# A change to a kernel

A Trainium2 kernel in raw Bass for eight cores. Each change is traced through the code before it is run; then its result is given, and at the end why.

## The inputs

From the reference program:

~~~python
D_MODEL = 1024
BATCH = 1
SEQ = 1024
DEPTH = 1
CHUNK = 64
MEM_LEN = 256
Q_BLOCK = 128
FOX_HEADS = 8
FOX_HEAD_DIM = 64
FOX_WIDTH = FOX_HEADS * FOX_HEAD_DIM
FORGET_BIAS = 2.0
SSM_GROUP = 16
SSM_WIDTH = 512
SSM_GROUPS = SSM_WIDTH // SSM_GROUP
SSM_STATE = 64
DT_MIN = 1e-3
DT_MAX = 1e-1
CA_HEADS = 8
CA_HEAD_DIM = 64
CA_WIDTH = CA_HEADS * CA_HEAD_DIM
CA_LEFT_CHUNKS = 8
CA_BAND = (CA_LEFT_CHUNKS + 1) * CHUNK
REL_MIN = -(CHUNK - 1)
REL_MAX = 4 * CHUNK
N_REL = REL_MAX - REL_MIN + 1
N_BRANCH = 3
XA_HEADS = 4
XA_HEAD_DIM = D_MODEL // XA_HEADS
D_FF = 2816
CONV_WIDTH = 3
DN_ALPHA = (2 * DEPTH) ** 0.25
DN_BETA = (8 * DEPTH) ** -0.25
LN_EPS = 1e-5
NEG_INF = -1e30
_SPLITS = (FOX_WIDTH, FOX_WIDTH, FOX_WIDTH, FOX_HEADS, SSM_WIDTH,
           CA_WIDTH, CA_WIDTH, CA_WIDTH, D_MODEL, D_MODEL, D_MODEL)
N_IN = sum(_SPLITS)
kernel_name = "hybrid_fox_s5_chunkattn_deepnorm"
~~~

The reference program's inputs, by name, type and shape, before any split over the cores:

~~~text
x: float32 [1, 1024, 1024]
mem: float32 [1, 256, 1024]
w_in: float32 [1, 1024, 6664]
b_in: float32 [1, 6664]
ssm_lambda_re: float32 [1, 32, 64]
ssm_lambda_im: float32 [1, 32, 64]
ssm_log_dt: float32 [1, 32]
ssm_b_re: float32 [1, 32, 64, 16]
ssm_b_im: float32 [1, 32, 64, 16]
ssm_c_re: float32 [1, 32, 16, 64]
ssm_c_im: float32 [1, 32, 16, 64]
ssm_d: float32 [1, 512]
ca_rel_bias: float32 [1, 8, 320]
w_fox_o: float32 [1, 512, 1024]
w_ssm_glu: float32 [1, 512, 2048]
w_ca_o: float32 [1, 512, 1024]
w_o: float32 [1, 1024, 1024]
xa_wq: float32 [1, 1024, 1024]
xa_wkv: float32 [1, 1024, 2048]
xa_wo: float32 [1, 1024, 1024]
ffn_w_up: float32 [1, 1024, 5632]
ffn_conv_w: float32 [1, 3, 2816]
ffn_conv_b: float32 [1, 2816]
ffn_w_down: float32 [1, 2816, 1024]
ln_g: float32 [1, 3, 1024]
ln_b: float32 [1, 3, 1024]
~~~

## The kernel

This version passes the check below. Parts that the changes do not touch are left out, as marked.

~~~python
from contextlib import ExitStack
import concourse.bass as bass
from concourse import mybir
F32 = mybir.dt.float32
F32R = mybir.dt.float32r
BF16 = mybir.dt.bfloat16
ALU = mybir.AluOpType
ACT = mybir.ActivationFunctionType
AXX = mybir.AxisListType.X
CORES = 8
P = 128
D = 1024
S = 1024
KD = D // P
HALF = 512
HD = 64
HEADS = 8
PAIRS = HEADS // 2
QN = S // CORES
HALO = 2
OWN = QN + HALO
NX = S + HALO
PRIOR = NX - OWN
NPB = PRIOR // P
K0 = HALO
CA0 = NX - OWN - 8 * 64 - 64 + HALO
CAK = NX - CA0
CAQ = 640
CAH = 576
MEM = 256
XH_HEADS = 4
# ... lines 32 to 37 left out
LOWEST = -3.0e38
# ... lines 39 to 43 left out
ST = 16
# ... lines 45 to 47 left out
STAGES = (("su", 2), ("fk", 2), ("fv", 2), ("ck", 2), ("cv", 2), ("fq", 2), ("cq", 2), ("gs", 4),
# ... lines 49 to 58 left out
PAIR_LIST = []
for _name, _count in STAGES[5:]:
    if _name in ("glu", "foxo", "cao"):
        PAIR_LIST += [(_name, j, [2 * SLOT0[_name] + j]) for j in range(2 * _count)]
    elif _name == "down":
# ... lines 64 to 67 left out
PAIR0 = {}
for _m, (_name, _j, _) in enumerate(PAIR_LIST):
    PAIR0.setdefault(_name, _m)
PAIR_PIECE = {m: pcs for m, (_, _, pcs) in enumerate(PAIR_LIST)}
STAGE_PAIRS = {n: [m for m, (s, _, _) in enumerate(PAIR_LIST) if s == n] for n, _ in STAGES[5:]}
# ... lines 73 to 83 stand in the diff
    return place, gate
HOME, HOME_GATE = homes()
def pair_bank(m):
# ... lines 87 to 92 stand in the diff
PAIR_BANK = [pair_bank(m) for m in range(len(PAIR_LIST))]
PAIR_BEFORE = [max((k for k in range(m) if PAIR_BANK[k] == PAIR_BANK[m]), default=None)
               for m in range(len(PAIR_LIST))]
ACT_EMPTIES = ("fq", "cq", "gs", "gate", "km", "vm", "vl", "xq")
# ... lines 97 to 103 stand in the diff
BLOCKS += [(1, "u", 1, b) for b in range(NPB)]
OUTER = 6
OWN0, U1 = NPB, NPB + 4
SU_BLOCKS = len(BLOCKS)
# ... lines 108 to 116 left out
for _j, (_s, _, _, _) in enumerate(BLOCKS):
    FIRST.setdefault(_s, _j)
N_BLOCKS = len(BLOCKS)
SPLIT_AFTER = {FIRST.get(_s + 1, N_BLOCKS) - 1: _s for _s in range(1, NA)}
SPLIT_AFTER[U1 + 2] = 0
def block_bank(j):
    return j if j < OUTER else (j - OUTER) % 4
# ... lines 124 to 130 stand in the diff
G_AFTER = {}
for _t, _b in enumerate([1, 1, 2, 2, 3, 3] + [4, 4, 5, 6, 7, 8, 9, 10, 10, 11]):
    G_AFTER.setdefault(FIRST[SLOT0["fk"] + 1] + _b, []).append(_t)
assert FIRST[SLOT0["fv"]] == FIRST[SLOT0["fk"] + 1] + 4
# ... lines 135 to 150 stand in the diff
def unit_width(u):
    kind, h = UNITS[u]
    return S if kind == "fox" else CAH if h < 0 else CAQ
def turns(u):
    kind, h = UNITS[u]
    if kind == "fox":
        cols = [(P * b, b) for b in range(8)]
    elif h < 0:
        cols = [(0, 0)] + [(64 + P * b, b + 1) for b in range(4)]
    else:
        cols = [(P * b, b) for b in range(5)]
    return [cols[:4], cols[4:]]
def hybrid_layer(nc, xT, x_own, memT, w_slots, w_ff, b_ff, b_cols, su_bias, valid_u, valid_k, fox_halo_mask,
                 ca_mask, ca_halo_mask, halo_on, g_row, b_row, back_count, lam_re, lam_im, log_dt, b_re, b_im, c_re, c_im,
                 ssm_d, rel, rel_halo, conv, ln_cols, cum_scratch, out):
    with ExitStack() as ctx:
        sem = lambda name: ctx.enter_context(nc.semaphore(name))
        base, KB = 16512, 1024
        def at(name, kb, cols, dt=F32):
            return nc.alloc_sbuf_tensor_at(name, [P, cols], dt, offset=base + int(kb * KB))
        XH, XL = at("XH", 0, KD * NX, F32R), at("XL", 32.25, KD * NX, F32R)
        WH, WL = at("WH", 80.5, RING * PC, F32R), at("WL", 96.5, RING * PC, F32R)
        KTF, VF = at("KTF", 112.5, PAIRS * S), at("VF", 128.5, 8 * HALF)
        KTC, VC = at("KTC", 144.5, PAIRS * CAK), at("VC", 155.5, 6 * HALF)
# ... lines 175 to 189 left out
        IDN, ONES = at("IDN", 184, P), at("ONES", 184.5, P)
        IDB, CMB = at("IDB", 185, P, BF16), at("CMB", 185.25, P, BF16)
        BC, WARM = at("BC", 185.5, 52), at("WARM", 185.71875, 1)
        CONV, LNC = at("CONV", 185.75, FF_TILES * 4), at("LNC", 186.125, 4 * KD)
        DC = at("DC", 186.375, 8)
        MX = at("MX", 186.5, 8)
        UOWN = at("UOWN", 186.5625, PAIRS * OWN)
# ... lines 197 to 201 left out
        VK8 = at("VK8", 203.25, S)
        VROW, SUB = at("VROW", 203.25, PRIOR), at("SUB", 191.25, HALF)
        VROWR, SUBH, SUBL = at("VROWR", 161, PRIOR, F32R), at("SUBH", 193.25, HALF, F32R), at("SUBL", 164.5, HALF, F32R)
        BACKN = at("BACKN", 167, P)
        WFF = at("WFF", 207.25, 64)
        T4, YG = at("T4", 199.25, 4 * OWN), at("YG", 201.3125, 4 * OWN)
        P4, HH = at("P4", 203.375, 4 * OWN), at("HH", 205.4375, 4 * OWN)
# ... lines 209 to 224 stand in the diff
        MRAW = at("MRAW", 197, KD * MEM)
        KM, VM = at("KM", 157.5, KD * MEM), at("VM", 16, 2 * D)
        QX, OXP = at("QX", 24.25, KD * OWN), at("OXP", 28.5, KD * OWN)
        SX, PTX = at("SX", 57, XH_HEADS * MEM), at("PTX", 39, 2 * 2 * OWN)
        MXX = at("MXX", 56, 4 * (XH_HEADS + 1))
        SXH, HTX = at("SXH", 41.25, MEM), at("HTX", 42.25, 2 * 8)
        QBX = at("QBX", 42.5, 64)
# ... lines 232 to 238 left out
        PS = ctx.enter_context(nc.psum_tensor("PS", [P, 8 * HALF], F32))
        bank = lambda b: PS[:, b * HALF:(b + 1) * HALF]
# ... lines 241 to 247 left out
        ktf, ktc, vf, vc = v3(KTF, PAIRS, S), v3(KTC, PAIRS, CAK), v3(VF, 8, HALF), v3(VC, 6, HALF)
        pt = v4(PT, 2, 8, OWN)
# ... lines 250 to 260 left out
        params, wff_loaded, sub_loaded = sem("params_loaded"), sem("ff_weights_loaded"), sem("su_bias_loaded")
        sub_hi, sub_lo = sem("su_bias_hi"), sem("su_bias_lo")
        xraw = [sem(f"x_loaded{k}") for k in range(KD)]
        x_hi, x_lo, wff_hi, wff_lo = sem("x_hi"), sem("x_lo"), sem("ff_hi"), sem("ff_lo")
        raw = [sem(f"w_loaded{b}") for b in range(len(RAWS))]
        w0_hi, w0_lo, w_hi, w_lo = sem("w_first_hi"), sem("w_first_lo"), sem("w_hi"), sem("w_lo")
        rates, ff_lo = sem("rates_loaded"), sem("forget_remainders")
        pair_done, pr_act, pr_dve = sem("pair_done"), sem("pair_emptied_by_act"), sem("pair_emptied_by_dve")
        pool_set, wff_clear, consts = sem("pool_set"), sem("ff_weights_cleared"), sem("consts_built")
        su, sa = sem("setup_dve"), sem("setup_act")
        ff_done, cum_out = sem("forget_logits_done"), sem("cum_stored")
        blk_done, blk_free = sem("block_done"), sem("block_copied")
        bt_turned, bt_copied = sem("bt_turned"), sem("bt_copied")
        mags, tt_ready, tt_turned, tj_copied = (sem("magnitudes"), sem("table_ready"), sem("table_turned"),
                                                sem("table_copied"))
        g_done, g_mult, g_used, h0 = sem("g_done"), sem("g_mult"), sem("g_used"), sem("start_state")
        bu, turned, yadd, scanned, back, h_ready, ch, y_done = (
            sem("scan_" + n) for n in ("bu", "turned", "yadd", "scanned", "back", "state", "ch", "y_done"))
        xres_loaded = sem("own_x_loaded")
        qbd_ready = sem("q_halo_ready")
# ... lines 281 to 288 stand in the diff
            "turned", "t_copied", "halo_cols", "pv", "o_copied"))
        ffs, ffa, cum_ready, b_ready = (sem("forget_logs"), sem("forget_softplus"), sem("cum_ready"),
                                        sem("b_matrices"))
        y_act = sem("ssm_gelu")
        merged, mem_loaded = sem("merged"), sem("mem_loaded")
        dv = sem("dve_chain")
        lns = [{n: sem(f"ln{k}_{n}") for n in ("mean", "centred", "squared", "var", "veps", "sqrt", "rstd",
                                               "normed0", "normed", "scaled0",
                                               "scaled", "masked")} for k in range(2)]
        ln3 = {n: sem("ln3_" + n) for n in ("params", "turned", "copied", "stats", "step", "sqrt", "ready",
                                              "normed", "scaled", "shifted")}
        xa = {n: sem("xa_" + n) for n in ("q_halo", "s", "max", "nmax", "exp", "rsum", "p", "t", "copied",
                                          "halo_cols", "pv", "out")}
        conv_step, gelu_done = sem("conv_step"), sem("gelu_done")
        out_stored = sem("out_stored")
# ... lines 304 to 306 left out
        def split_hi(act, q):
# ... lines 308 to 312 left out
            act.activation(wh(q), raw_piece(q), ACT.Copy).then_inc(w_hi, 1)
# ... lines 314 to 320 left out
        def emptied(m):
            return (pr_act if PAIR_LIST[m][0] in ACT_EMPTIES else pr_dve), emptied_count(m)
# ... lines 323 to 330 left out
        def pe_pair(pe, m, x, ready=None):
# ... lines 332 to 335 left out
            for f in range(2):
                for k in range(nk):
# ... lines 338 to 340 left out
                    c0 = k % 4 * 256 + f * P
# ... lines 342 to 369 left out
        def pe_own(pe, j):
# ... lines 371 to 374 left out
            for k in range(KD):
                w = raw_piece(2 * s + k // 4)
                c0 = k % 4 * 256 + a % 2 * P
# ... lines 378 to 407 left out
        def act_block(act, j):
            s, kind, a, b = BLOCKS[j]
            src = bank(block_bank(j))
# ... lines 411 to 414 left out
            else:
                dst, n, scale, col = {"o": (uown[:, a, :], OWN, 1.0, "su"),
# ... lines 417 to 469 left out
        def dve_scan(dve, k):
# ... lines 471 to 501 left out
            if k >= SCAN_LAG and (k - SCAN_LAG) % 4 == 3:
                i = (k - SCAN_LAG) // 4
                dve.wait_ge(ch, 4 * i + 4)
                dve.scalar_tensor_tensor(uown[:, i, :], uown[:, i, :], DC[:, i:i + 1],
                                         bank(7)[:, 0:OWN], ALU.mult,
                                         ALU.add).then_inc(y_done, 1)
        def pool_scan(pool, k):
# ... lines 509 to 516 left out
            if k:
# ... lines 518 to 521 left out
                if j >= 2:
                    pool.wait_ge(ch, j - 1)
                pool.tensor_tensor(HH[:, h:h + OWN], p4(0), p4(1), ALU.subtract)
# ... lines 525 to 659 stand in the diff
                mm = pe.matmul(dst[:, 0:w], ONES[:, :], src[:, k, :], start=(k == 0), stop=(k == KD - 1))
            mm.then_inc(done, 1)
        halves_of = lambda h: slice(4 * h, 4 * h + 4)
# ... lines 663 to 730 left out
        km, vm = v3(KM, KD, MEM), v3(VM, 2, D)
# ... lines 732 to 748 left out
            dve.tensor_scalar(x_col(r, 1, u), x_col(r, 0, u), -1.0, None, ALU.mult).then_inc(xa["nmax"], 1)
        def act_x_exp(act, u):
            r = x_rows(u)
            act.wait_ge(xa["nmax"], u + 1)
            act.activation(x_prob(u)[r, :], bank(X_BANK[u])[r, 0:MEM], ACT.Exp, bias=x_col(r, 1, u),
                           accum_out=x_col(r, 2, u)).then_inc(xa["exp"], 1)
# ... lines 755 to 770 left out
        def act_x_turn(act, u):
            src = bank(XT_BANK[u % 2])[:, 0:2 * P].rearrange("p (b q) -> p b q", q=P)
# ... lines 773 to 831 left out
            dve.tensor_scalar(stat(2), stat(1), LN_EPS, None, ALU.add).then_inc(ln3["step"], 1)
# ... lines 833 to 859 left out
        def _(sp_):
# ... lines 861 to 879 left out
            for k in range(KD):
                sp_.dma_start(XRAW[:, k * NX:(k + 1) * NX], xT[k]).then_inc(xraw[k], 16)
                c0 = k * 256
# ... lines 883 to 891 left out
        def _(pool):
# ... lines 893 to 898 left out
            pool.memset(CT[:, :], 0.0).then_inc(pool_set, 1)
            pool.wait_ge(pool_set, 1)
# ... lines 901 to 911 left out
            assert len(small) == N_SMALL
            pool.wait_ge(xraw[X_AHEAD], 32)
            for dst, src in small:
                pool.dma_start(dst, src).then_inc(params, 16)
            pool.wait_ge(cum_ready, 1)
            pool.dma_start(cum_scratch, FFE[0:8, :]).then_inc(cum_out, 16)
            for k in range(ST + 1):
                pool_scan(pool, k)
# ... lines 920 to 970 stand in the diff
                cp = pool.tensor_copy(QBX[:, 8 * c + c // 2:8 * c + c // 2 + 5:4], qx[:, c, 0:HALO])
            cp.then_inc(xa["q_halo"], 1)
            for h in range(XH_HEADS):
                pool.wait_ge(xa["copied"], 1)
                if h >= 2:
                    pool.wait_ge(xa["pv"], h - 1)
                src = HTX[:, :].rearrange("p (b q h) -> p b q h", q=HALO, h=XH_HEADS)
                pool.tensor_copy(ptx[:, h % 2, :, 0:HALO], src[:, :, :, h]).then_inc(xa["halo_cols"], 1)
            pool.wait_ge(xa["s"], XH_HEADS + 1)
            for dst, src in ((GROW, g_row), (BROW, b_row)):
                pool.dma_start(dst[:, :], src.partition_broadcast(P)).then_inc(ln3["params"], 16)
# ... lines 982 to 984 left out
        def _(act):
            act.dma_start(WFF[:, :], w_ff).then_inc(wff_loaded, 16)
            for dst, src in ((SP[:, 0:16], lam_re), (SP[:, 16:32], lam_im), (SP[:, 32:48], log_dt)):
                act.dma_start(dst, src).then_inc(rates, 16)
# ... lines 989 to 992 left out
            act.activation(wf[:, :, 0:8], v3(WFF, KD, 8), ACT.Copy).then_inc(wff_hi, 1)
            for k in range(KD):
                act.wait_ge(xraw[k], 32)
                act.activation(xh[:, k, :], XRAW[:, k * NX:(k + 1) * NX], ACT.Copy).then_inc(x_hi, 1)
                act.activation(w0_slice(wh, k), w0_slice(raw_piece, k), ACT.Copy).then_inc(w0_hi, 1)
                if k == 0:
                    act.wait_ge(rates, 48)
                    act.activation(spv(4), spv(2), ACT.Exp).then_inc(sa, 1)
                elif k == 1:
                    act.wait_ge(su, EXP_STEP)
                    act.activation(spv(6), spv(5), ACT.Exp).then_inc(sa, 1)
# ... lines 1004 to 1023 left out
            act.activation(FFE[0:8, :], FFE[0:8, :], ACT.Exp, scale=-1.0).then_inc(ffa, 1)
            act.wait_ge(ffa, 1)
            act.activation(FFE[0:8, :], FFE[0:8, :], ACT.Ln, bias=DC[0:8, 5:6]).then_inc(ffa, 1)
            def copy_bt():
                for c in range(2):
                    act.wait_ge(bt_turned, c + 1)
                    act.activation(BT[:, c * HALF:(c + 1) * HALF], bank(6 + c), ACT.Copy).then_inc(bt_copied, 1)
            def copy_table(n):
                g = TABLE_GROUPS - 1 - n
                act.wait_ge(tt_turned, n + 1)
                act.activation(TJ[:, g * HALF:(g + 1) * HALF], bank(4 + n % 4), ACT.Copy).then_inc(tj_copied, 1)
# ... lines 1035 to 1046 left out
            act.wait_ge(y_done, PAIRS)
            act.activation(UOWN[:, :], UOWN[:, :], ACT.Gelu_apprx_tanh).then_inc(y_act, 1)
            def after_pair(m):
                stage, j, _ = PAIR_LIST[m]
                two = slice(2 * j, 2 * j + 2)
                if stage not in ACT_EMPTIES and stage != "glu":
                    return
# ... lines 1054 to 1059 stand in the diff
                                            bias=BC[:, c:c + 1])
                    cp.then_inc(pr_act, 1)
                elif stage in ("gs", "gate"):
                    for f in range(2):
                        t = gate_tile(m) + f
                        c = B_COL["gate"] + t
                        cp = act.activation(gates[:, t, :], ps[:, f, :], ACT.Tanh, bias=BC[:, c:c + 1], scale=0.5)
                    cp.then_inc(pr_act, 1)
                elif stage == "glu":
                    act.activation(tg[:, j % 2, 0, :], ps[:, 1, :], ACT.Tanh, scale=0.5).then_inc(glu_sig, 1)
                elif stage == "km":
                    act.activation(km[:, two, :], ps, ACT.Copy, scale=0.0625).then_inc(pr_act, 1)
                elif stage == "xq":
                    act.activation(qx[:, two, :], ps, ACT.Copy).then_inc(pr_act, 1)
                else:
                    c = j + (len(STAGE_PAIRS["vm"]) if stage == "vl" else 0)
                    act.activation(vm[:, :, c * 256:(c + 1) * 256], ps, ACT.Copy).then_inc(pr_act, 1)
            for m in STAGE_PAIRS["fq"] + STAGE_PAIRS["cq"]:
# ... lines 1078 to 1092 stand in the diff
                if j == 0:
                    act_ln_begin(act, 0, rt, sq, OWN)
                elif j == 1:
                    act_ln_sqrt(act, 0, OWN)
                    act_ln_scale(act, 0, rt, xf, OWN)
            for m in STAGE_PAIRS["xq"]:
                after_pair(m)
# ... lines 1100 to 1120 left out
        def _(pe):
# ... lines 1122 to 1159 left out
            def filler(m):
                stage = PAIR_LIST[m][0]
                if stage == "glu":
                    pe.wait_ge(y_act, 1)
                    pe_pair(pe, m, uown)
                elif stage == "foxo":
                    pe.wait_ge(o_copied, PAIRS)
                    pe_pair(pe, m, of)
                elif stage == "cao":
                    pe.wait_ge(o_copied, 2 * PAIRS)
                    pe_pair(pe, m, oc)
                else:
                    pe_pair(pe, m, xres)
            pe.wait_ge(blk_free, N_BLOCKS)
# ... lines 1174 to 1188 stand in the diff
                dst = pair_out(m, 256)
                wait_banks(pe, m)
                wait_loaded(pe, m)
                for f in range(2):
                    for k in range(KD):
                        w = raw_piece(PAIR_PIECE[m][k // 4])[:, k % 4 * 256:(k % 4 + 1) * 256]
                        fs = slice(f * P, (f + 1) * P)
                        a, b = (w[:, fs], mraw[:, k, :]) if PAIR_LIST[m][0] == "km" else (mraw[:, k, fs], w)
                        mm = pe.matmul(dst[:, f, :], a, b, start=(k == 0), stop=(k == KD - 1))
                mm.then_inc(pair_done, 1)
            pe.wait_ge(mem_loaded, 16)
            for m in STAGE_PAIRS["km"]:
                memory_pair(m)
            for m in STAGE_PAIRS["wo"]:
# ... lines 1203 to 1211 left out
            pe.wait_ge(*emptied(PAIR0["xq"] + 3))
# ... lines 1213 to 1231 left out
        def _(dve):
# ... lines 1233 to 1383 left out
            def start_state():
# ... lines 1385 to 1389 left out
                last = lambda c: vt[:, :, c, P - 1:P].to_broadcast([P, ST, NPB])
# ... lines 1391 to 1432 left out
            def after_pair(m):
                stage, j, _ = PAIR_LIST[m]
                two = slice(2 * j, 2 * j + 2)
                if stage in ACT_EMPTIES:
                    return
                if stage == "down":
                    dve_down(dve, m)
                    return
                ps = pair_out(m)
                wait_pair(dve, m)
                if stage == "glu":
                    g, t = gates[:, 8 + j, :], tg[:, j % 2, 0, :]
                    dve.wait_ge(glu_sig, j + 1)
                    if j == 0:
                        dve.wait_ge(*emptied(STAGE_PAIRS["gs"][-1]))
                    STT(tg[:, j % 2, 1, :], t, 1.0, ps[:, 0, :], ALU.add, ALU.mult).then_inc(pr_dve, 1)
                    dve.wait_ge(*emptied(m))
                    chain(STT(g, g, 1.0, tg[:, j % 2, 1, :], ALU.add, ALU.mult))
                elif stage == "foxo":
                    g = gates[:, two, :]
                    if j == 0:
                        dve.wait_ge(*emptied(STAGE_PAIRS["gate"][-1]))
                    STT(g, g, 1.0, ps, ALU.add, ALU.mult).then_inc(pr_dve, 1)
                    dve.wait_ge(*emptied(m))
                    chain(STT(g, gates[:, 8 + 2 * j:10 + 2 * j, :], 0.5, g, ALU.mult, ALU.add))
                elif stage == "cao":
                    g = gates[:, 16 + 2 * j:18 + 2 * j, :]
                    STT(g, g, 1.0, ps, ALU.add, ALU.mult).then_inc(pr_dve, 1)
                    dve.wait_ge(*emptied(m))
                    TT(mgd[:, two, :], g, gates[:, two, :], ALU.add).then_inc(merged, 1)
                elif stage == "wo":
                    STT(rt[:, two, :], xres[:, two, :], DOUBLED * ALPHA, ps, ALU.mult, ALU.add).then_inc(pr_dve, 1)
                else:
                    STT(rt[:, two, :], xf[:, two, :], ALPHA, ps, ALU.mult, ALU.add).then_inc(pr_dve, 1)
            def halo_queries(kind, q):
                dve.wait_ge(*emptied(PAIR0["fq" if kind == "fox" else "cq"] + 1))
# ... lines 1469 to 1490 stand in the diff
            for j, m in enumerate(STAGE_PAIRS["vm"]):
                after_pair(m)
                if j == 0:
                    dve_ln_begin(dve, 0, rt, OWN)
                elif j == 1:
                    dve_ln_end(dve, 0, rt, xf, OWN, chain)
            for m in STAGE_PAIRS["xq"]:
                after_pair(m)
# ... lines 1499 to 1502 left out
            for m in STAGE_PAIRS["xo"]:
# ... lines 1504 to 1507 left out
            for i, m in enumerate(STAGE_PAIRS["up"]):
# ... lines 1509 to 1522 left out
                TT(hp[:, i, :], GL[:, i % 2 * QN:(i % 2 + 1) * QN], ps[:, 1, HALO:OWN], ALU.mult).then_inc(pr_dve, 1)
# ... lines 1524 to 1526 left out
def kernel(**inputs):
# ... lines 1528 to 1534 left out
    part = {n: (w_in[:, a:b], b_in[a:b]) for n, a, b in
            zip(("fq", "fk", "fv", "ff", "su", "cq", "ck", "cv", "gate"), cuts, cuts[1:])}
    def piece(w, k, c):
        rows = w[k * P:(k + 4) * P, c]
# ... lines 1539 to 1541 left out
    glu, up, dn, kv = g["w_ssm_glu"][0], g["ffn_w_up"][0], g["ffn_w_down"][0], g["xa_wkv"][0]
# ... lines 1543 to 1550 left out
        elif name in ("gs", "gate"):
            pieces += [piece(mats["gate"], k, span(j + (4 if name == "gs" or j >= 4 else 0)))
                       for j in range(count) for k in (0, 4)]
        elif name in ("foxo", "cao"):
# ... lines 1555 to 1590 left out
    for c in range(CORES):
        first = QN * (c + 1) - NX
# ... lines 1593 to 1608 left out
    args = {k[3:]: nc.dram_tensor(k, a.shape, mybir.dt.from_np(a.dtype), kind="ExternalInput").ap()
            for k, a in maps[0].items()}
    args["cum_scratch"] = nc.dram_tensor("cum_scratch", (8, S), F32, kind="Internal").ap()
    args["out"] = nc.dram_tensor("out_dram", (QN, D), F32, kind="ExternalOutput").ap()
# ... lines 1613 to 1615 left out
~~~

## The check

Each version is built for the chip and then run in the instruction-level simulator with its race detector on. The run must end, and the outputs must be finite and agree with the reference within bounds. A version can fail by a data race, a semaphore race, a deadlock, NaN or inf, wrong values, a read of memory that it has not written, or a refusal by the build. The simulator fills memory that was never written with NaN and refuses most reads of bytes that still belong to an earlier tile.

## Change 1, to the kernel above

~~~diff
--- before.py
+++ after.py
@@ -73,11 +73,11 @@
 SLOT_END = {q // 2: m for m, pcs in PAIR_PIECE.items() for q in pcs}
 def ring_place(q):
     return q % RING
-EXTRA_HOMES = ((8, PAIR0["km"] - 1), (9, PAIR0["km"] - 1), (10, PAIR0["km"] - 1), (11, PAIR0["km"] - 1),
+EXTRA_HOMES = ((7, PAIR0["cao"]), (8, PAIR0["km"] - 1), (9, PAIR0["km"] - 1), (10, PAIR0["km"] - 1), (11, PAIR0["km"] - 1),
                (12, PAIR0["vl"]), (13, PAIR0["xo"]))
 def homes():
     place, gate = {n: n % RAW_A for n in range(NA)}, {}
-    free = [(-1, b) for b in range(8)] + sorted((m, b) for b, m in EXTRA_HOMES)
+    free = [(-1, b) for b in range(7)] + sorted((m, b) for b, m in EXTRA_HOMES)
     for n in range(NA, N_SLOTS):
         gate[n], place[n] = free.pop(0)
         free = sorted(free + [(SLOT_END[n], place[n])])
@@ -87,6 +87,8 @@
     name, j, _ = PAIR_LIST[m]
     if name == "vl":
         return 2
+    if name in ("gs", "glu", "gate", "foxo", "cao"):
+        return (2, 4, 5)[m % 3]
     if name in ("up", "down"):
         return 4 + (m - PAIR0["up"]) % 4
     return 4 + m % 2
@@ -97,7 +99,6 @@
 def emptied_count(m):
     act = PAIR_LIST[m][0] in ACT_EMPTIES
     return sum((PAIR_LIST[k][0] in ACT_EMPTIES) == act for k in range(m + 1))
-T_BANK = (2, 6)
 X_BANK, XT_BANK, XV_BANK = (0, 1, 4, 5, 6), (7, 6), (0, 1)
 CK_CHUNK = CAK // 2
 BLOCKS = [(0, "u", 0, b) for b in range(NPB)] + [(f // 2, "o", f, 0) for f in range(4)]
@@ -124,7 +125,7 @@
 def bank_before(j):
     return max((i for i in range(j) if block_bank(i) == block_bank(j)), default=None)
 SCAN_LAG = 3
-XRES_TILES = 4
+XRES_TILES, MBH_TILES, MBT_TILES = 4, 8, 12
 assert KD * OWN <= XRES_TILES * 2 * VN
 TABLE_GROUPS = ST // 2
 TURN_AFTER = {FIRST[SLOT0["fk"] + 1] + _h: range(4 * _h, 4 * _h + 4) for _h in range(2)}
@@ -135,16 +136,22 @@
 SCAN_AFTER = {FIRST[SLOT0["fv"] + 1] + 4 + 5 * k // 4: k for k in range(ST + SCAN_LAG)}
 UNITS = [("fox", -1)] + [("fox", h) for h in range(HEADS)] + [("ca", -1)] + [("ca", h) for h in range(HEADS)]
 N_UNITS = len(UNITS)
+STEPS = [[0]] + [[2 * i + 1, 2 * i + 2] for i in range(PAIRS)]
+STEPS += [[HEADS + 1 + u for u in step] for step in STEPS]
 FIRST_FILL = STAGE_PAIRS["gs"][0]
-_fill = STAGE_PAIRS["gs"][1:] + STAGE_PAIRS["glu"] + STAGE_PAIRS["gate"] + STAGE_PAIRS["foxo"][:2]
-FILL_COUNT = (N_UNITS - 1) * [1] + [4]
-assert len(FILL_COUNT) == N_UNITS and sum(FILL_COUNT) == len(_fill)
-FILL = [_fill[sum(FILL_COUNT[:u]):sum(FILL_COUNT[:u + 1])] for u in range(N_UNITS)]
+_gs, _glu, _gate, _foxo = (STAGE_PAIRS[n] for n in ("gs", "glu", "gate", "foxo"))
+FILL = [(_gs[1:2], _gs[2:3]), (_gs[3:4], _glu[0:2]), (_glu[2:3], _glu[3:5]), (_glu[5:6], _glu[6:8]),
+        (_gate[0:1], _gate[1:2]), (_gate[2:3], _gate[3:4]), (_gate[4:5], _gate[5:6]), (_gate[6:7], _gate[7:8]),
+        (_foxo[0:1], _foxo[1:2]), (_foxo[2:3], _foxo[3:4])]
+assert len(FILL) == len(STEPS)
+assert [m for xy in FILL for part in xy for m in part] == _gs[1:] + _glu + _gate + _foxo
 B_COL = {"fk": 0, "ck": 4, "fv": 8, "cv": 12, "su": 16, "fq": 20, "cq": 24, "gate": 28}
 N_SMALL = 12
 EXP_STEP, SIN_STEP = 3, 14
 FFC = 40
 X_AHEAD = 5
+HW = P // PAIRS
+MB_RING = 4
 def gate_tile(m):
     stage, j, _ = PAIR_LIST[m]
     return KD + 2 * j if stage == "gs" or j >= 4 else 2 * j
@@ -209,16 +216,17 @@
         RAWS = [at(f"RAW{b}", kb, 2048) for b, kb in enumerate(
             (64.5, 72.5, 80.5, 96.5, 88.5, 104.5, 0, 8, 175.75, 189, 133.5, 141.5, 197, 16))]
         SB = at("SB", 16, 2 * S)
-        MB = at("MB", 24, 2 * S)
+        MB = [at(f"MB{b}", kb, S) for b, kb in enumerate((24, 28, 8, 12))]
         PT = at("PT", 32, 2 * 8 * OWN)
-        SBH, MBH = at("SBH", 40.25, S), at("MBH", 44.25, S)
+        SBH = at("SBH", 40.25, S)
+        MBH, MBT = at("MBH", 171.625, S), at("MBT", 175.75, S)
         HT = at("HT", 48.25, 2 * P)
         GATES = at("GATES", 49.5, 24 * OWN)
         TG = at("TG", 62, 2 * 2 * OWN)
         QF, QC = at("QF", 175.75, PAIRS * OWN), at("QC", 177.8125, PAIRS * OWN)
         OF, OC = at("OF", 179.875, PAIRS * OWN), at("OC", 181.9375, PAIRS * OWN)
         XRES = at("XRES", 167.5, KD * OWN)
-        QBD = {"fox": at("QBDF", 205.3125, 64), "ca": at("QBDC", 205.5625, 64)}
+        QBD = {"fox": at("QBDF", 205.3125, PAIRS * HW), "ca": at("QBDC", 205.8125, PAIRS * HW)}
         CAM, CAMH = at("CAM", 188.75, CAQ), at("CAMH", 191.25, CAH)
         MGD = at("MGD", 112.5, KD * OWN)
         RT, SQ = at("RT", 125, KD * OWN), at("SQ", 129.25, KD * OWN)
@@ -281,8 +289,9 @@
         glu_sig = sem("glu_sigmoid")
         masks_in, halo_in, halo_ready, ca_ready = (sem("chunk_masks_loaded"), sem("halo_bias_loaded"),
                                                    sem("halo_bias_ready"), sem("ca_bias_ready"))
-        mb_fox = [sem("fox_rows0"), sem("fox_rows1")]
-        mb_ca = [sem("ca_bias0"), sem("ca_bias1")]
+        mb_fox = [sem(f"fox_rows{b}") for b in range(MB_RING)]
+        mb_ca = [sem(f"ca_bias{b}") for b in range(MB_RING)]
+        halo_clear = sem("halo_bias_cleared")
         s_ready, s_sum, nmax, exp_done, rsum, p_ready = (sem("att_" + n) for n in (
             "scores", "summed", "nmax", "exp", "rsum", "p_ready"))
         t_ready, t_copied, ht_copied, pv, o_copied = (sem("att_" + n) for n in (
@@ -525,135 +534,156 @@
                 pool.tensor_tensor(HH[:, h + OWN:h + 2 * OWN], p4(2), p4(3), ALU.add).then_inc(h_ready, 1)
         head_index = lambda u: u - 1 if UNITS[u][0] == "fox" else u - 2
         unit_of_head = lambda v: v + 1 if v < HEADS else v + 2
-        def score_rows(u):
-            return slice(0, 16) if UNITS[u][1] < 0 else slice(0, P)
+        score_col = lambda u: 0 if UNITS[u][1] < 0 or UNITS[u][1] % 2 == 0 else 6 * HALF
+        turn_bank = lambda u, g: bank(score_col(u) // HALF + g)
+        def halo_rows(t, r):
+            q, e = divmod(r, 2)
+            return t[HEADS * q + e:HEADS * q + HEADS:2, :]
         def prob_tile(u):
             return SBH[:, :] if UNITS[u][1] < 0 else SB[:, head_index(u) % 2 * S:(head_index(u) % 2 + 1) * S]
-        def pe_scores(pe, u):
-            kind, h = UNITS[u]
-            n = unit_width(u)
+        def pe_scores(pe, step):
+            units = STEPS[step]
+            kind, h = UNITS[units[0]]
+            n = unit_width(units[0])
             q, keys = (qf, ktf) if kind == "fox" else (qc, ktc)
-            if u:
-                pe.wait_ge(s_sum, u)
+            if step:
+                pe.wait_ge(t_copied, 2 * units[0])
+            if step == 1:
+                pe.wait_ge(y_done, PAIRS)
             if h < 0:
                 pe.wait_ge(qbd_ready, 1 if kind == "fox" else 2)
+                for c in range(0, n, HALF):
+                    w = min(HALF, n - c)
+                    for p in range(PAIRS):
+                        g = slice(HW * p, HW * p + HW)
+                        mm = pe.matmul(PS[g, c:c + w], QBD[kind][:, g], keys[:, p, c:c + w], start=True, stop=True)
+                mm.then_inc(s_ready, 1)
+                return
+            p = h // 2
+            k0 = 0 if kind == "fox" else CAK - CAQ
             for c in range(0, n, HALF):
                 w = min(HALF, n - c)
-                if h < 0:
-                    for p in range(PAIRS):
-                        mm = pe.matmul(PS[0:16, c:c + w], QBD[kind][:, 16 * p:16 * p + 16],
-                                       keys[:, p, c:c + w], start=(p == 0), stop=(p == PAIRS - 1))
-                else:
-                    p, hh = divmod(h, 2)
-                    r = slice(HD * hh, HD * hh + HD)
-                    k0 = 0 if kind == "fox" else CAK - CAQ
-                    diagonal = kind == "fox" and c + w == n
-                    mm = pe.matmul(PS[:, c:c + w], q[r, p, HALO:OWN], keys[r, p, k0 + c:k0 + c + w],
-                                   start=True, stop=not diagonal)
-            if kind == "fox" and h >= 0:
-                mm = pe.matmul(PS[:, n - P:n], IDB[:, :], CMB[:, :], start=False, stop=True)
-            mm.then_inc(s_ready, 1)
+                last = c + w == n
+                for u in units:
+                    r = slice(HD * (UNITS[u][1] % 2), HD * (UNITS[u][1] % 2) + HD)
+                    c0 = score_col(u) + c
+                    mm = pe.matmul(PS[:, c0:c0 + w], q[r, p, HALO:OWN], keys[r, p, k0 + c:k0 + c + w],
+                                   start=True, stop=(kind != "fox" or not last))
+                    if last and kind != "fox":
+                        mm.then_inc(s_ready, 1)
+            if kind == "fox":
+                for u in units:
+                    c0 = score_col(u) + n
+                    pe.matmul(PS[:, c0 - P:c0], IDB[:, :], CMB[:, :], start=False, stop=True).then_inc(s_ready, 1)
         def pe_turn(pe, u, g):
             if g == 0:
                 pe.wait_ge(p_ready, u + 1)
-            if u:
-                pe.wait_ge(t_copied, 2 * u - 1 + g)
             src = prob_tile(u)
             for i, (col, _) in enumerate(turns(u)[g]):
-                mm = pe.transpose(bank(T_BANK[g])[:, i * P:(i + 1) * P], src[:, col:col + P], IDN[:, :])
+                mm = pe.transpose(turn_bank(u, g)[:, i * P:(i + 1) * P], src[:, col:col + P], IDN[:, :])
             mm.then_inc(t_ready, 1)
         def act_turn(act, u, g):
             kind, h = UNITS[u]
             blocks = turns(u)[g]
             n, b0 = len(blocks), blocks[0][1]
-            src = bank(T_BANK[g])[:, 0:n * P].rearrange("p (b q) -> p b q", q=P)
+            src = turn_bank(u, g)[:, 0:n * P].rearrange("p (b q) -> p b q", q=P)
             act.wait_ge(t_ready, 2 * u + g + 1)
             if h < 0:
                 c0 = (0 if kind == "fox" else P) + 16 * b0
-                act.activation(HT[:, c0:c0 + 16 * n].rearrange("p (b q) -> p b q", q=16), src[:, :, 0:16],
+                act.activation(HT[:, c0:c0 + 16 * n].rearrange("p (b g r) -> p b g r", g=PAIRS, r=4),
+                               src.rearrange("p b (g r) -> p b g r", r=HW)[:, :, :, 0:4],
                                ACT.Copy).then_inc(t_copied, 1)
             else:
-                v = head_index(u)
-                if g == 0 and v >= 2:
-                    act.wait_ge(pv, v - 1)
-                act.activation(pt[:, v % 2, b0:b0 + n, HALO:OWN], src, ACT.Copy).then_inc(t_copied, 1)
-        def pool_halo_cols(pool, v):
-            kind, h = UNITS[unit_of_head(v)]
-            pool.wait_ge(t_copied, 2 if kind == "fox" else 2 * (HEADS + 2))
-            if v >= 2:
-                pool.wait_ge(pv, v - 1)
-            c0, n, b0 = (0, 8, 0) if kind == "fox" else (P, 4, 1)
-            src = HT[:, c0 + 16 * b0:c0 + 16 * (b0 + n)].rearrange("p (b q h) -> p b q h", q=HALO, h=HEADS)
-            pool.tensor_copy(pt[:, v % 2, 0:n, 0:HALO], src[:, :, :, h]).then_inc(ht_copied, 1)
-        def pe_values(pe, u):
-            kind, h = UNITS[u]
-            if h < 0:
+                i = head_index(u) // 2
+                if i and g == 0:
+                    act.wait_ge(pv, 2 * i)
+                act.activation(pt[:, h % 2, b0:b0 + n, HALO:OWN], src, ACT.Copy).then_inc(t_copied, 1)
+        def pool_halo_cols(pool, i):
+            fox = i < PAIRS
+            pool.wait_ge(t_copied, 2 if fox else 2 * (HEADS + 2))
+            if i:
+                pool.wait_ge(pv, 2 * i)
+            c0, n, b0 = (0, 8, 0) if fox else (P, 4, 1)
+            src = HT[:, c0 + 16 * b0:c0 + 16 * (b0 + n)].rearrange("p (b g q e) -> p g e b q", g=PAIRS, q=HALO, e=2)
+            pool.tensor_copy(pt[:, :, 0:n, 0:HALO], src[:, i % PAIRS]).then_inc(ht_copied, 1)
+        def pe_values(pe, step):
+            units = STEPS[step]
+            kind = UNITS[units[0]][0]
+            if len(units) == 1:
                 return
-            v = head_index(u)
-            i, hh = divmod(v, 2)
-            pe.wait_ge(t_copied, 2 * u + 2)
-            pe.wait_ge(ht_copied, v + 1)
-            if i and hh == 0:
+            i = head_index(units[0]) // 2
+            pe.wait_ge(t_copied, 2 * units[1] + 2)
+            pe.wait_ge(ht_copied, i + 1)
+            if i:
                 pe.wait_ge(o_copied, i)
-            rows, cols = slice(HD * hh, HD * hh + HD), slice(HD * h, HD * h + HD)
-            p_ = pt[:, v % 2]
-            if kind == "fox":
-                for b in range(8):
-                    mm = pe.matmul(bank(3)[rows, 0:OWN], vf[:, b, cols], p_[:, b, :], start=(b == 0),
-                                   stop=(b == 7))
-            else:
-                for b in range(4):
-                    pe.matmul(bank(3)[rows, 0:OWN], vc[:, b + 1, cols], p_[:, b, :], start=(b == 0),
-                              stop=False)
-                first = HT[0:64, P:P + 16].rearrange("p (q h) -> p q h", q=HALO)
-                pe.matmul(bank(3)[rows, 0:HALO], vc[0:64, 0, cols], first[:, :, h], start=False,
-                          stop=False)
-                mm = pe.matmul(bank(3)[rows, HALO:OWN], vc[:, 5, cols], p_[:, 4, HALO:OWN],
-                               start=False, stop=True)
-            mm.then_inc(pv, 1)
-        def act_values(act, u):
-            kind, h = UNITS[u]
-            if h < 0 or h % 2 == 0:
+            first = HT[0:64, P:P + 16].rearrange("p (g q e) -> p g q e", g=PAIRS, q=HALO)
+            for b in range(8 if kind == "fox" else 6):
+                for u in units:
+                    h = UNITS[u][1]
+                    hh = h % 2
+                    rows, cols = slice(HD * hh, HD * hh + HD), slice(HD * h, HD * h + HD)
+                    p_ = pt[:, hh]
+                    if kind == "fox":
+                        mm = pe.matmul(bank(3)[rows, 0:OWN], vf[:, b, cols], p_[:, b, :], start=(b == 0),
+                                       stop=(b == 7))
+                        last = b == 7
+                    elif b < 4:
+                        mm = pe.matmul(bank(3)[rows, 0:OWN], vc[:, b + 1, cols], p_[:, b, :], start=(b == 0),
+                                       stop=False)
+                        last = False
+                    elif b == 4:
+                        mm = pe.matmul(bank(3)[rows, HALO:OWN], vc[:, 5, cols], p_[:, 4, HALO:OWN],
+                                       start=False, stop=False)
+                        last = False
+                    else:
+                        mm = pe.matmul(bank(3)[rows, 0:HALO], vc[0:64, 0, cols], first[:, h // 2, :, hh], start=False,
+                                       stop=True)
+                        last = True
+                    if last:
+                        mm.then_inc(pv, 1)
+        def act_values(act, step):
+            units = STEPS[step]
+            if len(units) == 1:
                 return
-            v = head_index(u)
-            i, p = v // 2, h // 2
-            act.wait_ge(pv, v + 1)
+            kind, h = UNITS[units[0]]
+            i, p = head_index(units[0]) // 2, h // 2
+            act.wait_ge(pv, 2 * i + 2)
             dst, c = (of, B_COL["fv"] + p) if kind == "fox" else (oc, B_COL["cv"] + p)
             act.activation(dst[:, p, :], bank(3)[:, 0:OWN], ACT.Identity,
                            bias=BC[:, c:c + 1]).then_inc(o_copied, 1)
         def dve_rowmax(dve, u):
             kind, h = UNITS[u]
-            n, b, r = unit_width(u), u % 2, score_rows(u)
+            n, b, c0 = unit_width(u), u % 2, score_col(u)
             if h < 0:
                 dve.wait_ge(halo_ready, 1 if kind == "fox" else 2)
-                bias = MBH[r, 0:n]
+                bias = MBH[:, 0:n]
             else:
                 v = head_index(u)
                 if kind == "fox":
-                    dve.wait_ge(mb_fox[v % 2], 16 * (v // 2 + 1))
+                    dve.wait_ge(mb_fox[v % MB_RING], 16 * (v // MB_RING + 1))
                 else:
                     dve.wait_ge(ca_ready, v - HEADS + 1)
-                bias = MB[:, v % 2 * S:v % 2 * S + n]
+                bias = MB[v % MB_RING][:, 0:n]
+                if v >= 2:
+                    dve.wait_ge(t_ready, 2 * (unit_of_head(v - 2) + 1))
             dve.wait_ge(s_ready, u + 1)
-            if u >= 2:
-                dve.wait_ge(t_ready, 2 * (u - 1))
-            dve.tensor_tensor_reduce(prob_tile(u)[r, 0:n], PS[r, 0:n], bias, 1.0, LOWEST, ALU.add, ALU.max,
-                                     MX[r, b:b + 1]).then_inc(s_sum, 1)
+            dve.tensor_tensor_reduce(prob_tile(u)[:, 0:n], PS[:, c0:c0 + n], bias, 1.0, LOWEST, ALU.add, ALU.max,
+                                     MX[:, b:b + 1]).then_inc(s_sum, 1)
             dve.wait_ge(s_sum, u + 1)
-            dve.tensor_scalar(MX[r, 2 + b:3 + b], MX[r, b:b + 1], -1.0, None, ALU.mult).then_inc(nmax, 1)
+            dve.tensor_scalar(MX[:, 2 + b:3 + b], MX[:, b:b + 1], -1.0, None, ALU.mult).then_inc(nmax, 1)
         def act_exp(act, u):
-            n, b, r = unit_width(u), u % 2, score_rows(u)
-            x = prob_tile(u)[r, 0:n]
+            n, b = unit_width(u), u % 2
+            x = prob_tile(u)[:, 0:n]
             act.wait_ge(nmax, u + 1)
-            act.activation(x, x, ACT.Exp, bias=MX[r, 2 + b:3 + b],
-                           accum_out=MX[r, 4 + b:5 + b]).then_inc(exp_done, 1)
+            act.activation(x, x, ACT.Exp, bias=MX[:, 2 + b:3 + b],
+                           accum_out=MX[:, 4 + b:5 + b]).then_inc(exp_done, 1)
         def dve_normalise(dve, u):
-            n, b, r = unit_width(u), u % 2, score_rows(u)
-            x = prob_tile(u)[r, 0:n]
+            n, b = unit_width(u), u % 2
+            x = prob_tile(u)[:, 0:n]
             dve.wait_ge(exp_done, u + 1)
-            dve.reciprocal(MX[r, 6 + b:7 + b], MX[r, 4 + b:5 + b]).then_inc(rsum, 1)
+            dve.reciprocal(MX[:, 6 + b:7 + b], MX[:, 4 + b:5 + b]).then_inc(rsum, 1)
             dve.wait_ge(rsum, u + 1)
-            dve.tensor_scalar(x, x, MX[r, 6 + b:7 + b], None, ALU.mult).then_inc(p_ready, 1)
+            dve.tensor_scalar(x, x, MX[:, 6 + b:7 + b], None, ALU.mult).then_inc(p_ready, 1)
         def pe_sums(pe, dst, src, w, ready, done):
             pe.wait_ge(*ready)
             for k in range(KD):
@@ -920,51 +950,64 @@
                 if k == XRES_TILES:
                     pool.dma_start(XRES[:, :].rearrange("p (k t) -> p k t", k=KD),
                                    x_own.rearrange("k p t -> p k t")).then_inc(xres_loaded, 16)
+                if k == MBH_TILES:
+                    pool.memset(MBH[:, :], 0.0).then_inc(halo_clear, 1)
+                    pool.wait_ge(halo_clear, 1)
+                    pool.wait_ge(cum_out, 16)
+                    for r in range(4):
+                        pool.dma_start(MBH[r:P:HW, :], cum_scratch[r % 2:HEADS:2, :]).then_inc(halo_in, 16)
+                if k == MBT_TILES:
+                    pool.memset(MBT[:, :], 0.0).then_inc(halo_clear, 1)
+                    pool.wait_ge(halo_clear, 2)
+                    for r in range(4):
+                        pool.dma_start(MBT[r:P:HW, :], halo_rows(fox_halo_mask, r)).then_inc(halo_in, 16)
+            pool.wait_ge(halo_in, 128)
+            pool.tensor_tensor(MBH[:, :], MBH[:, :], MBT[:, :], ALU.add).then_inc(halo_ready, 1)
             pool.wait_ge(y_done, PAIRS)
             pool.dma_start(CAM[:, :], ca_mask).then_inc(masks_in, 16)
-            pool.dma_start(CAMH[0:16, :], ca_halo_mask).then_inc(masks_in, 16)
+            pool.memset(CAMH[:, :], 0.0).then_inc(halo_clear, 1)
+            pool.wait_ge(halo_clear, 3)
+            for r in range(4):
+                pool.dma_start(CAMH[r:P:HW, :], halo_rows(ca_halo_mask, r)).then_inc(masks_in, 16)
             pool.memset(QBD["fox"][:, :], 0.0)
             pool.memset(QBD["ca"][:, :], 0.0).then_inc(pool_set, 1)
-            pool.dma_start(MRAW[:, :].rearrange("p (k t) -> p k t", k=KD),
-                           memT.rearrange("k p t -> p k t")).then_inc(mem_loaded, 16)
             pool.wait_ge(blk_done, N_BLOCKS)
-            pool.memset(SBH[:, :], 0.0).then_inc(pool_set, 1)
-            pool.wait_ge(cum_out, 16)
-            for q in range(HALO):
-                pool.dma_start(MBH[8 * q:8 * q + 8, :], cum_scratch).then_inc(halo_in, 16)
-            pool.dma_start(MB[0:16, S:2 * S], fox_halo_mask).then_inc(halo_in, 16)
             def rows(v):
-                if v >= 2:
-                    pool.wait_ge(s_sum, unit_of_head(v - 2) + 1)
-                b = v % 2
+                b = v % MB_RING
+                if v >= MB_RING:
+                    pool.wait_ge(s_sum, unit_of_head(v - MB_RING) + 1)
                 if v < HEADS:
-                    pool.dma_start(MB[:, b * S:(b + 1) * S],
-                                   cum_scratch[v:v + 1, :].partition_broadcast(P)).then_inc(mb_fox[b], 16)
+                    pool.dma_start(MB[b][:, :], cum_scratch[v:v + 1, :].partition_broadcast(P)).then_inc(mb_fox[b], 16)
                 else:
-                    pool.dma_start(MB[:, b * S:b * S + CAQ], rel[v - HEADS]).then_inc(mb_ca[b], 16)
-                    pool.wait_ge(masks_in, 32)
-                    pool.wait_ge(mb_ca[b], 16 * ((v - HEADS) // 2 + 1))
-                    pool.tensor_tensor(MB[:, b * S:b * S + CAQ], MB[:, b * S:b * S + CAQ], CAM[:, :],
-                                       ALU.add).then_inc(ca_ready, 1)
-            rows(0)
-            pool.wait_ge(halo_in, 48)
-            pool.tensor_tensor(MBH[0:16, :], MBH[0:16, :], MB[0:16, S:2 * S], ALU.add).then_inc(halo_ready, 1)
-            pool.wait_ge(halo_ready, 1)
-            rows(1)
-            pool.wait_ge(s_sum, 1)
-            pool.dma_start(MBH[0:16, 0:CAH], rel_halo).then_inc(halo_in, 16)
-            pool.wait_ge(halo_in, 64)
-            pool.wait_ge(masks_in, 32)
-            pool.tensor_tensor(MBH[0:16, 0:CAH], MBH[0:16, 0:CAH], CAMH[0:16, :],
-                               ALU.add).then_inc(halo_ready, 1)
-            for v in range(2 * HEADS):
-                pool_halo_cols(pool, v)
-                if v + 2 < 2 * HEADS:
-                    rows(v + 2)
+                    pool.dma_start(MB[b][:, 0:CAQ], rel[v - HEADS]).then_inc(mb_ca[b], 16)
+            def mask_rows(v):
+                b = v % MB_RING
+                pool.wait_ge(masks_in, 80)
+                pool.wait_ge(mb_ca[b], 16 * ((v - HEADS) // MB_RING + 1))
+                pool.tensor_tensor(MB[b][:, 0:CAQ], MB[b][:, 0:CAQ], CAM[:, :], ALU.add).then_inc(ca_ready, 1)
+            for v in range(MB_RING):
+                rows(v)
+            for i in range(HEADS):
+                pool_halo_cols(pool, i)
+                for v in range(2 * i + MB_RING, min(2 * i + MB_RING + 2, 2 * HEADS)):
+                    rows(v)
+                if i == 0:
+                    pool.wait_ge(s_sum, 1)
+                    for r in range(4):
+                        pool.dma_start(MBH[r:P:HW, 0:CAH], halo_rows(rel_halo, r)).then_inc(halo_in, 16)
+                elif i == 1:
+                    pool.wait_ge(halo_in, 192)
+                    pool.wait_ge(masks_in, 80)
+                    pool.tensor_tensor(MBH[:, 0:CAH], MBH[:, 0:CAH], CAMH[:, :], ALU.add).then_inc(halo_ready, 1)
+                    pool.dma_start(MRAW[:, :].rearrange("p (k t) -> p k t", k=KD),
+                                   memT.rearrange("k p t -> p k t")).then_inc(mem_loaded, 16)
+                for v in range(2 * i + 2, 2 * i + 4):
+                    if HEADS <= v < 2 * HEADS:
+                        mask_rows(v)
             pool.wait_ge(pv, 2 * HEADS)
             pool.memset(SXH[:, :], 0.0)
             pool.memset(QBX[:, :], 0.0).then_inc(pool_set, 1)
-            pool.wait_ge(pool_set, 4)
+            pool.wait_ge(pool_set, 3)
             pool_ln_end(pool, 0, rt, OWN)
             pool.wait_ge(*emptied(PAIR0["xq"] + 3))
             for c in range(KD):
@@ -1054,6 +1097,8 @@
                 wait_pair(act, m)
                 ps = pair_out(m, 256 if stage in ("km", "vm", "vl") else OWN)
                 if stage in ("fq", "cq"):
+                    if m == 0:
+                        act.wait_ge(halo_ready, 1)
                     for f in range(2):
                         c = B_COL[stage] + 2 * j + f
                         cp = act.activation((qf if stage == "fq" else qc)[:, 2 * j + f, :], ps[:, f, :], ACT.Identity,
@@ -1078,15 +1123,19 @@
                 after_pair(m)
             act_exp(act, 0)
             after_pair(FIRST_FILL)
-            for u in range(N_UNITS):
-                act_turn(act, u, 0)
-                act_turn(act, u, 1)
-                if u + 1 < N_UNITS:
-                    act_exp(act, u + 1)
-                for m in FILL[u]:
+            for step, (before, behind) in enumerate(FILL):
+                for u in STEPS[step]:
+                    act_turn(act, u, 0)
+                    act_turn(act, u, 1)
+                for m in before:
                     after_pair(m)
-                act_values(act, u)
-            for m in STAGE_PAIRS["foxo"][2:] + STAGE_PAIRS["cao"] + STAGE_PAIRS["km"] + STAGE_PAIRS["wo"]:
+                if step + 1 < len(STEPS):
+                    for u in STEPS[step + 1]:
+                        act_exp(act, u)
+                act_values(act, step)
+                for m in behind:
+                    after_pair(m)
+            for m in STAGE_PAIRS["cao"] + STAGE_PAIRS["km"] + STAGE_PAIRS["wo"]:
                 after_pair(m)
             for j, m in enumerate(STAGE_PAIRS["vm"]):
                 after_pair(m)
@@ -1174,15 +1223,18 @@
             pe_scores(pe, 0)
             filler(FIRST_FILL)
             pe.wait_ge(*emptied(PAIR0["cq"] + 1))
-            for u in range(N_UNITS):
-                if u + 1 < N_UNITS:
-                    pe_scores(pe, u + 1)
-                pe_turn(pe, u, 0)
-                pe_turn(pe, u, 1)
-                for m in FILL[u]:
+            for step, (before, behind) in enumerate(FILL):
+                for u in STEPS[step]:
+                    pe_turn(pe, u, 0)
+                    pe_turn(pe, u, 1)
+                for m in before:
                     filler(m)
-                pe_values(pe, u)
-            for m in STAGE_PAIRS["foxo"][2:] + STAGE_PAIRS["cao"]:
+                if step + 1 < len(STEPS):
+                    pe_scores(pe, step + 1)
+                pe_values(pe, step)
+                for m in behind:
+                    filler(m)
+            for m in STAGE_PAIRS["cao"]:
                 filler(m)
             mraw = v3(MRAW, KD, MEM)
             def memory_pair(m):
@@ -1469,22 +1521,25 @@
                 for h in range(HEADS):
                     p, hh = divmod(h, 2)
                     r = slice(HD * hh, HD * hh + HD)
-                    cp = dve.tensor_copy(QBD[kind][r, 16 * p + h:16 * p + h + 9:8], q[r, p, 0:HALO])
+                    cp = dve.tensor_copy(QBD[kind][r, HW * p + hh:HW * p + hh + 3:2], q[r, p, 0:HALO])
                 cp.then_inc(qbd_ready, 1)
             dve.wait_ge(pool_set, 2)
             for kind, q in (("fox", qf), ("ca", qc)):
                 halo_queries(kind, q)
-            dve.wait_ge(pool_set, 3)
             dve_rowmax(dve, 0)
             dve_normalise(dve, 0)
             after_pair(FIRST_FILL)
-            for u in range(N_UNITS):
-                if u + 1 < N_UNITS:
-                    dve_rowmax(dve, u + 1)
-                    dve_normalise(dve, u + 1)
-                for m in FILL[u]:
+            for step, (before, behind) in enumerate(FILL):
+                for m in before:
                     after_pair(m)
-            for m in STAGE_PAIRS["foxo"][2:] + STAGE_PAIRS["cao"]:
+                if step + 1 < len(STEPS):
+                    for u in STEPS[step + 1]:
+                        dve_rowmax(dve, u)
+                    for u in STEPS[step + 1]:
+                        dve_normalise(dve, u)
+                for m in behind:
+                    after_pair(m)
+            for m in STAGE_PAIRS["cao"]:
                 after_pair(m)
             for m in STAGE_PAIRS["km"] + STAGE_PAIRS["wo"]:
                 after_pair(m)
~~~

### Trace

1. Hunks in order.
- `EXTRA_HOMES`/`homes`: RAW7 (8..16 KB) leaves the initial free list and joins at `PAIR0["cao"]`.
- `pair_bank`: gs, glu, gate, foxo and cao rotate over banks 2, 4, 5 by `m % 3`; `T_BANK` goes.
- Constants `MBH_TILES`, `MBT_TILES`, `STEPS`, `FILL`, `HW`=32, `MB_RING`=4.
- Buffers: MB becomes four rows (24, 28, 8, 12 KB); MBH 171.625; MBT 175.75; QBD 128 columns each.
- Semaphores: `mb_fox`/`mb_ca` ×4, `halo_clear`.
- Attention: heads in pairs, scores in banks 0-1 and 6-7, transposes into the same banks, halo rows at 32 per pair group.
- Pool: MBH/MBT filled during the scan, new `rows`/`mask_rows`; MRAW load later; SBH memset gone.
- ACT: `halo_ready` wait before fq; step loops on ACT, PE and DVE.
- `halo_queries` columns.

2. Does RAW7 collide with MB[2], MB[3] (8..16 KB)? The last MB reader is `dve_rowmax` of head 15, in the last scoring step. cao pairs wait `o_copied, 2 * PAIRS`, behind that read. XH also lies there, and `rows` follows `pool.wait_ge(blk_done, N_BLOCKS)`. Closed for those two.

3. Halo layout. Partition 32g+2q+e holds head 2g+e, query q. `MBH[r:P:HW]` with r=3 takes `cum_scratch[1:8:2]`, heads 1,3,5,7: agrees. `halo_rows(t, 3)` gives rows 9,11,13,15, i.e. q=1, e=1: agrees. QBD columns `HW*p+hh` and +2 agree. Unused columns are zero, so their scores are 0 plus a zeroed bias: finite. Each group matmul writes its own 32-partition quadrant with `start=True`, and zero regions are per bank × quadrant, so groups do not clear each other.

4. Halo counts. `halo_in`: 4+4 DMAs give 128, and 4 more give 192. `masks_in`: 16+64=80. `halo_clear` 1, 2, 3 are each waited on before the DMA that follows the memset. `pool_set`: 1, 2, then 3, and the wait is 3. The last `halo_in` group is issued only after the 128 wait. All match.

5. MBH and MBT overlay the scan's tiles. XRES spans 167.5..171.5625, MBH ends at 175.625, MBT at 179.75. MBT needs 12.25 KB = 3136 floats under 12·2·VN, so VN≥131, while the assert shows only VN≥130. VN, the tile buffer and its reads are left out, so this cannot be decided. QF at 175.75 overlaps MBT: `if m == 0: act.wait_ge(halo_ready, 1)` stands before its first write, and `halo_ready` comes from the add that reads MBT.

6. Scores. Step 1 waits `t_copied, 2` (halo banks 0,1 free) and `y_done, PAIRS` (bank 7 free). Middle step 3, units 5,6: `t_copied, 10` covers units 0..4. Step 5 is unit 9, waiting 18. Last step, units 16,17: 32 covers units 0..15. Transposes wait for `p_ready`, which follows the rowmax read of the same bank. SB is rewritten after `t_ready, 2*(unit_of_head(v-2)+1)`. MX columns alternate with u%2, and each pair has one of each parity. Closed.

7. Values. `pt` is rewritten by ACT after `pv, 2*i` and by Pool after the same count. In bank 3 the two heads use quadrants 0-1 and 2-3, so interleaved `start` flags are independent. ca starts at b=0 over all 130 columns, and the halo matmul adds with `start=False`. SBH without its memset: all 128 rows of 0:n are now written, and ca turns reach 64+512=576. Complete.

8. Pool order. `rows(4)` waits `s_sum, 2`, head 0's rowmax. `mask_rows(8)` and `(9)` run at i=3, after `pv, 6`; head 8 is in step 6, which needs them later. `rows(8)` was issued at i=2. No cycle there.

9. Filler order: the assert keeps list order, so `emptied_count` holds on ACT and DVE. What did the old bank choice give besides PSUM? ACT on glu j runs `act.activation(tg[:, j % 2, 0, :], ps[:, 1, :], ACT.Tanh, scale=0.5).then_inc(glu_sig, 1)` with only `wait_pair(act, m)` before it. DVE reads that half in `STT(tg[:, j % 2, 1, :], t, 1.0, ps[:, 0, :], ...)`. The write of glu j must follow DVE's read of glu j-2. With bank `4 + m % 2`, PE could start pair m only after pair m-2 was emptied by that very STT (`pr_dve`), so `pair_done` carried the order. Now the previous user of the bank is m-3.

10. Does anything else order it? With fq 0-1, cq 2-3, gs 4-7, glu 8-15: glu2 is m=10, bank `(2,4,5)[1]`=4, previous user m=7, a gs pair that ACT empties. Thus `pair_done` for m=10 says nothing of DVE's glu0. ACT's sequence: step 1 behind does glu0, glu1; step 2 does `act_turn` of units 3,4, then glu2. `t_ready` for units 3,4 needs their `p_ready`. In DVE's step 1, rowmax and normalise of units 3,4 come before the behind part, so those `p_ready` increments precede DVE's glu0. `act_values(act, 1)` precedes glu0 and waits on PE. No wait between therefore reports DVE's glu0 STT.

11. Other trips. glu3 against glu1: between them ACT runs `act_exp` of units 5,6, whose `nmax` follows DVE's before part (glu2) and so glu1: ordered. glu4 against glu2 is ordered the same way, since DVE waits `emptied(m)` in glu2. glu5 (m=13, bank 4, previous m=10=glu2) against glu3: ACT has only glu4 (m=12, bank 2, previous m=9=glu1) and the turns of units 5,6 between, and the `p_ready` of those units precedes DVE's glu3. Unordered again. glu6 and glu7 follow exps whose `nmax` comes after DVE's glu5: ordered.

12. Could `wait_pair` or `wait_banks` hold more? Their bodies are left out. `PAIR_BEFORE` is keyed on the same bank, and the printed glu branch has no wait for `pr_dve`. The weight DMAs are tied by `SLOT_END` to pairs consumed by PE, not to DVE's reads. On the printed lines ACT's write of `tg[:, 0, 0, :]` for glu2 and DVE's read for glu0 stand on two queues without an edge.

13. Weighing. Deadlock, layout and counts close. The VN question would also be an overlap of accesses but is undecided. The missing edge on TG follows from the change from two rotating banks to three and is met in step 2 of attention; a race detector should report it even if DVE is usually ahead. The forecast is a data race on TG.

Verdict before the run: it fails with a data race (chance of passing: 14 in 100).

### Result

The version failed with a data race.

~~~text
RaceCondition: Single-core race (core 0)
WRITE(TG_129) without proper synchronization with prior op READ(TG_129) which is DVE instruction #551, but this WRITE is only synchronized with DVE instructions through #550.
Prior Instruction I-5930 : DVE TensorScalarPtr wait:S[pair_emptied_by_act]>=8 out=[dt.float32@TG_129_set+130:[[520, 128], [1, 130]]] in=[dt.float32@TG_129_set:[[520, 128], [1, 130]], 1, dt.float32@PS_set+2560:[[4096, 128], [1, 130]]] op0=AluOpType.add reverse0=False op1=AluOpType.mult reverse1=False apply_transpose=False is_tensor_scalar_addr=False is_scalar_tensor_tensor=True is_tensor_tensor_scan=False negate_second_output=False  update:S[pair_emptied_by_dve]++1
Current Instruction I-997 : ACT Activation wait:S[pair_done]>=11 out=[dt.float32@TG_129_set:[[520, 128], [1, 130]]] in=[dt.float32@PS_set+2178:[[4096, 128], [1, 130]], 0, 0.5, 0] func=ActivationFunctionType.Tanh  update:S[glu_sigmoid]++1
~~~

## Trying a fix

Steps 9 to 11 found it. `S[pair_done]>=11` marks ACT's glu2 Tanh (m=10) writing `tg[:, 0, 0, :]`. I-5930, DVE #551, is glu0's STT reading that half; ACT is ordered only through #550. A wait in ACT's glu branch for `emptied(m - 2)` also covers glu5 after glu3.

~~~diff
--- before.py
+++ after.py
@@ -1112,4 +1112,6 @@
                     cp.then_inc(pr_act, 1)
                 elif stage == "glu":
+                    if j >= 2:
+                        act.wait_ge(*emptied(m - 2))
                     act.activation(tg[:, j % 2, 0, :], ps[:, 1, :], ACT.Tanh, scale=0.5).then_inc(glu_sig, 1)
                 elif stage == "km":
~~~

For a glu pair `emptied(m - 2)` names `pr_dve` and the count raised by the STT that read the same half, so every reuse is ordered. DVE reaches glu j-2 needing only `glu_sig` j-1 and exps that ACT has issued earlier, so no cycle forms. The counts stay as they are. The remaining risk is a second fault in later attention steps, the chunk rows or the moved buffers, which this early stop hid. Chance of passing: 80 in 100.

The patched version passed the check.

The run confirms that the added wait closes the race and that no later fault was hidden; the patched version was not run on a chip. It cures: ACT now waits for the last reader, giving up its lead over DVE at glu 2 and glu 5 alone. No further place needs mending. The forecast's "needing only `glu_sig` j-1 and exps" is false: DVE also runs `wait_pair(dve, m)` and, at glu 0, waits for the last gs pair.

## Why change 1 failed

A buffer half may be rewritten once a wait covers its last reader. Before the change, `return 4 + m % 2` gave that by way of PSUM: PE could refill a bank only after the STT of pair m-2 had emptied it, so `pair_done` protected `tg` as well. A chip is exposed too: the Trainium skill's architecture overview says that engines run in parallel and that unsynchronised access to one memory is a real hazard. An early write could give glu 0 the wrong tanh.

The trace in hindsight. The forecast was right. Steps 9 and 10 decided it, and the message confirms the pair that they name. Step 12 rested partly on the left-out bodies of `wait_pair` and `wait_banks`; the message settles that they add no edge here. Step 11's second case, glu 5 against glu 3, was not reported before the stop and is likely. The patched version orders it with the same wait. Step 5's doubt about VN rested on left-out lines; the passing run shows no checker objection to that overlay, though it does not print VN.

To carry over. When a change alters how PSUM banks rotate, list every buffer whose reuse the old rotation may have ordered, such as one that alternates with the same pairs, and check that its reuse is still ordered after the last reader, by a wait of its own or through other waits, since the old bank reuse may have been the only edge.
